# A change to a kernel

A Trainium2 kernel in raw Bass. Each change is traced through the code before it is run; then its result is given, and at the end why.

## The inputs

From the reference program:

~~~python
D_MODEL = 2048
BATCH = 1
SEQ = 256
DEPTH = 1
POOL_WINDOWS = (2, 4, 8, 16)
POOL_GROUP = D_MODEL // 8
POOL_WIDTH = POOL_GROUP * len(POOL_WINDOWS)
ATTN_HEADS = 16
ATTN_KV_HEADS = 4
ATTN_HEAD_DIM = 64
ATTN_WINDOW = 128
ATTN_BLOCK = 128
Q_WIDTH = ATTN_HEADS * ATTN_HEAD_DIM
KV_WIDTH = ATTN_KV_HEADS * ATTN_HEAD_DIM
RET_HEADS = 4
RET_KEY_DIM = 256
RET_VALUE_DIM = 512
RET_CHUNK = 128
RQK_WIDTH = RET_HEADS * RET_KEY_DIM
RV_WIDTH = RET_HEADS * RET_VALUE_DIM
FFN_HIDDEN = 5632
RMS_EPS = 1e-6
N_BRANCHES = 3
IN_SPLITS = (POOL_WIDTH, Q_WIDTH, KV_WIDTH, KV_WIDTH, RQK_WIDTH, RQK_WIDTH, RV_WIDTH, RV_WIDTH)
IN_WIDTH = int(sum(IN_SPLITS))
IN_OFFSETS = tuple(int(o) for o in np.cumsum(IN_SPLITS)[:-1])
kernel_name = "hybrid_gated_pool_swa_retention_macaron"
_drawn_inputs = setup_inputs
def setup_inputs(seed: int = 0) -> dict:
    key = jax.random.key(seed)
    ks = jax.random.split(key, 32)
    f32 = jnp.float32
    def dense(k, shape, fan_in):
        return jax.random.normal(k, shape, f32) * (fan_in ** -0.5)
    def gain(k, shape):
        return 1.0 + 0.05 * jax.random.normal(k, shape, f32)
    L, D, F = DEPTH, D_MODEL, FFN_HIDDEN
    return {
        "x": jax.random.normal(ks[0], (BATCH, SEQ, D), f32),
        "ffn1_pre": gain(ks[1], (L, D)),
        "ffn1_up": dense(ks[2], (L, D, 2 * F), D),
        "ffn1_down": dense(ks[3], (L, F, D), F),
        "ffn1_post": gain(ks[4], (L, D)),
        "mix_pre": gain(ks[5], (L, D)),
        "w_in": dense(ks[6], (L, D, IN_WIDTH), D),
        "pool_w": dense(ks[7], (L, len(POOL_WINDOWS), POOL_GROUP, POOL_GROUP), POOL_GROUP),
        "pool_scale": gain(ks[8], (L, POOL_WIDTH)),
        "attn_sinks": jax.random.normal(ks[9], (L, ATTN_HEADS), f32),
        "ret_norm": gain(ks[10], (L, RV_WIDTH)),
        "w_pool_out": dense(ks[11], (L, POOL_WIDTH, D), POOL_WIDTH),
        "w_attn_out": dense(ks[12], (L, Q_WIDTH, D), Q_WIDTH),
        "w_ret_out": dense(ks[13], (L, RV_WIDTH, D), RV_WIDTH),
        "w_gate": dense(ks[14], (L, D, N_BRANCHES * D), D),
        "w_out": dense(ks[15], (L, D, D), D),
        "mix_post": gain(ks[16], (L, D)),
        "ffn2_pre": gain(ks[17], (L, D)),
        "ffn2_up": dense(ks[18], (L, D, 2 * F), D),
        "ffn2_down": dense(ks[19], (L, F, D), F),
        "ffn2_post": gain(ks[20], (L, D)),
    }
def setup_inputs(seed=0):
    import zlib
    import numpy as np
    out = dict(_drawn_inputs(seed))
    spreads = {}
    factors = {'ret_norm': 3.008, 'ffn2_post': 3.634, 'pool_scale': 3.216, 'attn_sinks': 2.86}
    for name, (base, spread) in spreads.items():
        noise = np.random.default_rng([zlib.crc32(name.encode()), seed]).standard_normal(out[name].shape)
        drawn = base * np.exp(spread * noise) if base else spread * noise
        out[name] = __import__('jax').numpy.asarray(drawn.astype(out[name].dtype))
    for name, factor in factors.items():
        out[name] = (out[name] * factor).astype(out[name].dtype)
    return out
~~~

## The kernel

This version passes the check below. Parts that the changes do not touch are left out, as marked.

~~~python
import concourse.bass as bass
from concourse import mybir
from contextlib import ExitStack
P = 128
D = 2048
SEQ = 256
MT = SEQ // P
FFN = 5632
STRIP = 512
CH = D // STRIP
SLOTS = 4
KG = 2
# ... lines 13 to 26 left out
NUP = FFN // STRIP
SECTIONS = [("up0", NUP, 2 * GD, 2), ("down0", CH // 2, 2 * GF, 2),
            ("kv", 1, GD, 1), ("heads", KVH, 4 * GD, 4), ("merge", CH, 4 * GD + 2 * GH, 6), ("out", CH // 2, 2 * GD, 2),
            ("up1", NUP, 2 * GD, 2), ("down1", CH // 2, 2 * GF, 2)]
# ... lines 31 to 74 left out
def hybrid_trunk(nc, t, out):
# ... lines 76 to 88 left out
    with ctx:
        place = {"at": 16512}
        def sb(name, shape, dt, at=None):
            size = 4
            for n in shape[1:]:
                size *= n
            if at is None:
                at = place["at"]
                place["at"] += -(-size // 32) * 32
            return nc.alloc_sbuf_tensor_at(name, shape, dt, offset=at)
# ... lines 99 to 102 left out
        w_raw = sb("w_raw", [P, SLOTS, KG * STRIP], f32)
        w_hi = sb("w_hi", [P, SLOTS, KG * STRIP], f32r)
        w_lo = sb("w_lo", [P, SLOTS, KG * STRIP], f32r)
        tmp_at = place["at"]
        gate_sb = sb("gate_sb", [P, MT, STRIP], f32)
        hid_sb = sb("hid_sb", [P, MT, STRIP], f32)
        junk = sb("junk", [P, D], f32, at=tmp_at)
        ident = sb("ident", [P, P], f32)
        dist = sb("dist", [P, 2 * P], f32)
        pre_gain = sb("pre_gain", [P, 3, KD], f32)
        ret_gain = sb("ret_gain", [P, KD], f32)
        pool_gain = sb("pool_gain", [P, KD // 2], f32)
        neg_slope = sb("neg_slope", [P, HEADS], f32)
        sink = sb("sink", [P, HEADS], f32)
        neg_sink = sb("neg_sink", [P, HEADS], f32)
        sq_pre = sb("sq_pre", [P, MT], f32)
        sq_strip = sb("sq_strip", [P, 2, MT], f32)
        sq_post = sb("sq_post", [P, 3, MT], f32)
        sq_o = sb("sq_o", [P, MT], f32)
        mean_sq = sb("mean_sq", [P, 7, MT], f32)
        rs_pre = sb("rs_pre", [P, 3, MT], f32)
# ... lines 124 to 129 stand in the diff
        den = sb("den", [P, QPK], f32)
        rden = sb("rden", [P, QPK], f32)
        r = place["at"]
        act_hi = sb("act_hi", [P, KF, SEQ], f32r, at=r)
        act_lo = sb("act_lo", [P, KF, SEQ], f32r, at=r + 4 * KF * SEQ)
        post_gain = sb("post_gain", [P, D], f32, at=r + 8 * KF * SEQ)
        assert r + 8 * KF * SEQ + 4 * D <= nc.sbuf_usable_end
        y_ffn = sb("y_ffn", [P, KD, SEQ], f32, at=x_at)
        place["at"] = r
        retT_hi = sb("retT_hi", [P, KD, SEQ], f32r)
        retT_lo = sb("retT_lo", [P, KD, SEQ], f32r)
        attT_hi = sb("attT_hi", [P, KD // 2, SEQ], f32r)
        attT_lo = sb("attT_lo", [P, KD // 2, SEQ], f32r)
# ... lines 143 to 152 left out
        o_junk = sb("o_junk", [P, STRIP], f32, at=s_at)
# ... lines 154 to 162 left out
        merged = sb("merged", [P, CH, MT, STRIP], f32, at=m_at)
        y_mix = sb("y_mix", [P, KD, SEQ], f32, at=m_at)
        assert m_at + 4 * CH * MT * STRIP <= r + 8 * KF * SEQ
        ys = [y_ffn, y_mix, y_ffn]
        acc = [[ctx.enter_context(nc.psum_tensor(f"acc{q}{m}", [P, STRIP], f32)) for m in range(MT)] for q in range(2)]
        bank = [ctx.enter_context(nc.psum_tensor(f"bank{b}", [P, STRIP], f32)) for b in range(4)]
# ... lines 169 to 185 left out
        out_landed = sem("out_landed")
        setup_done = sem("setup_done")
# ... lines 188 to 191 left out
        y_ready = sem("y_ready")
        y_scaled = sem("y_scaled")
        h_ready = sem("h_ready")
# ... lines 195 to 225 left out
        def wait_strip(eng, sec, i, n):
            eng.wait_ge(w_used, group(sec, i, n) + 1 + SLOTS)
        def wait_strip_read(eng, sec, i, k):
            eng.wait_ge(acc_read[pair_of(sec, k)], strip_in_pair(sec, i, k) + 2)
        def wait_filled(eng, piece, b, n=0):
            eng.wait_ge(filled[b], use(piece, b, n) + 1)
        def wait_read(eng, piece, b, n=0):
            eng.wait_ge(read[b], use(piece, b, n) + 2)
        def wait_rounded(eng, piece, b, n=0):
            eng.wait_ge(rounded[b], use(piece, b, n, SPLITS) + 1)
        def chunk_bank(name, c, m):
            j = MT * c + m if name == "x0" else CH * m + c
            return j % 4, j // 4
        def tile(x, k, m):
            return x[:, k:k + 4, m * P:(m + 1) * P]
        def y_of(y, c, m):
# ... lines 242 to 248 stand in the diff
                eng.wait_ge(h_ready, MT * sum(DVE_CHUNKS[:blk]) + m * on_dve + c + 1)
            else:
                eng.wait_ge(h_ready_pool, MT * sum(CH - d for d in DVE_CHUNKS[:blk]) + m * (CH - on_dve) + c - on_dve + 1)
        MEAN = {"pre0": 0, "post0": 1, "pre1": 3, "o": 4, "post1": 4 + KVH, "pre2": 6 + KVH, "post2": 7 + KVH}
        MEAN_ROW = {"pre0": 0, "post0": 1, "pre1": 2, "o": 3, "post1": 4, "pre2": 5, "post2": 6}
        AHEAD = {"down0": 0, "merge": CH // 2, "out": CH // 2 + CH, "down1": CH + CH}
        SQUARES, at = {}, 0
        for name, sets in (("pre0", 1), ("down0", CH), ("pre1", 1), ("out", CH), ("pre2", 1), ("down1", CH)):
# ... lines 257 to 266 stand in the diff
                s = n % SLOTS
                sp.wait_ge(w_split, group(sec, i, n) + 1)
                sp.dma_start(slot(s), src).then_inc(w_landed[s], 16)
            def slot(s):
                return w_raw[:, s, :].rearrange("p (kk n) -> p kk n", kk=KG)
            def load_two_blocks(sec, i, n, src0, src1):
                s, half = n % SLOTS, STRIP // 2
                sp.wait_ge(w_split, group(sec, i, n) + 1)
                sp.dma_start(slot(s)[:, :, 0:half], src0).then_inc(w_landed[s], 16)
                sp.dma_start(slot(s)[:, :, half:], src1).then_inc(block1_landed[s], 16)
            def up_loads(f):
                with sp.Fori(0, NUP) as i:
                    for n in range(2 * GD):
                        col = i * STRIP + (n // GD) * FFN
                        load(f"up{f}", i, n, up[f][n % GD][:, :, ds(col, STRIP)])
                        if f == 0 and n in (1, 3):
                            with sp.If(i < 1):
                                for c in ((1,) if n == 1 else (2, 3)):
                                    load_x(c)
            def down_loads(f):
                with sp.Fori(0, CH // 2) as i:
                    for n in range(2 * GF):
                        load(f"down{f}", i, n, down[f][n % GF][:, :, ds((2 * i + n // GF) * STRIP, STRIP)])
# ... lines 290 to 295 stand in the diff
            for n in range(GD):
                load("kv", 0, n, w_in[n][:, :, OFF_K:OFF_K + STRIP])
            with sp.Fori(0, KVH) as g:
                for n in range(4 * GD):
                    strip, k = n // GD, n % GD
                    if strip < 2:
                        off = OFF_XP if strip == 0 else OFF_RQ
                        load_two_blocks("heads", g, n, w_in[k][:, :, ds(g * PG + off, PG)],
                                        w_in[k][:, :, ds(g * PG + (off + KVH * PG), PG)])
                    else:
                        off = OFF_RV if strip == 2 else OFF_RG
                        load("heads", g, n, w_in[k][:, :, ds(g * RVD + off, STRIP)])
            with sp.Fori(0, CH) as c:
                n = 0
                for br in range(3):
                    for k in range(GD):
                        load("merge", c, n, w_gate[k][:, :, ds(c * STRIP + br * D, STRIP)])
                        n += 1
                    for k in range(GD if br == 2 else GH):
                        load("merge", c, n, w_branch[br][k][:, :, ds(c * STRIP, STRIP)])
                        n += 1
            with sp.Fori(0, CH // 2) as i:
                for n in range(2 * GD):
                    load("out", i, n, w_out[n % GD][:, :, ds((2 * i + n // GD) * STRIP, STRIP)])
# ... lines 320 to 327 stand in the diff
            def per_k_tile(v):
                return v.rearrange("(k p) -> p k", p=P)
            def on_all(v, n):
                return v.rearrange("(a n) -> a n", a=1).broadcast_to([P, n])
            ctx.enter_context(nc.allow_non_contiguous_dma(reason="a few KB of gains, one element for each partition"))
            pool.dma_start(pre_gain[:, 0, :], per_k_tile(t["ffn1_pre"][0])).then_inc(gain0_landed, 16)
            pool.memset(minus_half[:, :], -0.5).then_inc(setup_done, 1)
            pool.wait_ge(x_landed[CH - 1], 16)
            for f, name in ((1, "mix_pre"), (2, "ffn2_pre")):
                pool.dma_start(pre_gain[:, f, :], per_k_tile(t[name][0])).then_inc(consts_landed, 16)
            pool.dma_start(ret_gain[:, :], per_k_tile(t["ret_norm"][0])).then_inc(consts_landed, 16)
            pool.dma_start(pool_gain[:, :], per_k_tile(t["pool_scale"][0])).then_inc(consts_landed, 16)
            pool.dma_start(dist[:, :], t["c_dist"]).then_inc(consts_landed, 16)
            pool.dma_start(neg_slope[:, :], t["c_neg_slope"]).then_inc(consts_landed, 16)
            pool.dma_start(sink[:, :], on_all(t["attn_sinks"][0], HEADS)).then_inc(consts_landed, 16)
            pool.dma_start(post_gain[:, :], on_all(t["ffn1_post"][0], D)).then_inc(gain_landed, 16)
            pool.wait_ge(setup_done, 1)
            def rsqrt(what, dst, g=0):
                pool.wait_ge(mean_ready, MEAN[what] + g + 1)
                pool.tensor_tensor(dst, mean_sq[:, MEAN_ROW[what], :], minus_half[:, :], ALU.pow).then_inc(rs_ready, 1)
            scaled = {"n": 0}
            def residual(blk):
                for m in range(MT):
                    row = MEAN_ROW[f"post{blk}"]
                    pool.wait_ge(mean_ready, MEAN[f"post{blk}"] + m + 1)
                    pool.tensor_tensor(rs_post[:, blk, m:m + 1], mean_sq[:, row, m:m + 1], minus_half[:, m:m + 1],
# ... lines 354 to 363 stand in the diff
                        pool.wait_ge(y_scaled, scaled["n"])
                        pool.tensor_tensor(hc, hc, y, ALU.add).then_inc(h_ready_pool, 1)
            rsqrt("pre0", rs_pre[:, 0, :])
            residual(0)
            wait_strip(pool, "down0", CH // 2 - 1, 2 * GF - 1)
            pool.memset(k_pad[:, :, :, :], 0.0).then_inc(pads_zeroed, 1)
            pool.memset(v_now[:, :, :], 0.0).then_inc(pads_zeroed, 1)
            def tables(g):
                pool.dma_start(decay[:, :], t["c_decay"][g]).then_inc(tables_landed, 16)
                pool.dma_start(band[:, :], t["c_band"][g]).then_inc(tables_landed, 16)
                pool.dma_start(pool_w[:, :, :], t["pool_w"][0][g].rearrange("(k p) n -> p k n", p=P)).then_inc(tables_landed, 16)
            tables(0)
            rsqrt("pre1", rs_pre[:, 1, :])
# ... lines 377 to 388 left out
        def _(pe):
            def products(sec, i, n, hi, lo, kt, k, first, last, tiles=range(MT)):
# ... lines 391 to 396 left out
                for kk in range(KG):
                    for m in tiles:
                        xh = hi[:, kt + kk, m * P:(m + 1) * P]
                        xl = lo[:, kt + kk, m * P:(m + 1) * P]
                        wh = w_hi[:, s, kk * STRIP:(kk + 1) * STRIP]
                        wl = w_lo[:, s, kk * STRIP:(kk + 1) * STRIP]
# ... lines 403 to 407 left out
                elif last:
                    mm.then_inc(tile0_done, 1)
            def tile_by_tile(groups, between={}):
                product, ns = groups
                for m in range(MT):
                    for j, n in enumerate(ns):
                        product(n, (m,))
                        if (m, j) in between:
                            between[m, j]()
# ... lines 417 to 426 left out
            def transpose_h(blk, c, m):
                if blk == 0:
                    pe.wait_ge(x_landed[c], 16)
                else:
                    wait_h(pe, blk - 1, m, c)
                transpose_chunk(f"x{blk}", c, m, h[:, m, c * STRIP:(c + 1) * STRIP])
# ... lines 433 to 446 left out
                    claim(f"hidden{f}", m, p)
                    for k in range(4):
                        last = transpose(bank[m][:, k * P:(k + 1) * P], hid_sb[:, m, k * P:(k + 1) * P])
                    last.then_inc(filled[m], 1)
            def head(product, i, transpose_piece):
                def pieces(*cs):
                    def do():
                        if i is None:
                            for c in cs:
                                transpose_piece(c, 1)
                        else:
                            with pe.If(i < 1):
# ... lines 459 to 465 stand in the diff
                        with pe.If(i > final - 1):
                            for c in (0, 1):
                                transpose_piece(c, 0)
                tile_by_tile((product, range(total - SLOTS, total)), {(1, SLOTS - 2): pieces})
            def swiglu(f):
                with pe.Fori(0, NUP) as i:
                    def product(n, tiles=range(MT)):
                        k = n % GD
                        if n < GD:
                            wait_xT(f"x{2 * f}", k, tiles)
                        products(f"up{f}", i, n, xT_hi, xT_lo, KG * k, n // GD, k == 0, k == GD - 1, tiles)
                    if f == 1:
                        head(product, i, lambda c, m: transpose_h(2, c, m))
                    for n in range(SLOTS if f == 1 else 0, 2 * GD):
# ... lines 480 to 488 stand in the diff
                with pe.Fori(0, CH // 2) as i:
                    def product(n, tiles=range(MT)):
                        k = n % GF
                        if k == GF - 2 and tiles[0] == 0:
                            for m in range(MT):
                                wait_read(pe, f"hidden{f}", m, NUP - 1)
                        products(f"down{f}", i, n, act_hi, act_lo, KG * k, n // GF, k == 0, k == GF - 1, tiles)
                    for n in range(2 * GF - SLOTS):
                        product(n)
                        if n == SLOTS:
                            with pe.If(i < 1):
                                hidden_transposes(f, NUP - 1)
                    tail(product, 2 * GF, i, CH // 2 - 1, (lambda c, m: transpose_h(1, c, m)) if f == 0 else None)
            pe.sem_inc(w_used, SLOTS)
            for b in range(4):
                pe.sem_inc(read[b], 1)
# ... lines 505 to 512 stand in the diff
            def kv_product(n, tiles=range(MT)):
                wait_xT("x1", n, tiles)
                products("kv", 0, n, xT_hi, xT_lo, KG * n, 0, n == 0, n == GD - 1, tiles)
            head(kv_product, None, lambda c, m: transpose_h(1, c, m))
            for n in range(SLOTS, GD):
                kv_product(n)
            def k_transposes():
                wait_strip_read(pe, "kv", 0, 0)
                for b in range(4):
                    m, odd = b % 2, b // 2
                    claim("k", b)
                    for g in range(KVH):
# ... lines 525 to 545 left out
            def scores(g, m):
                piece, w = f"score{m}", P * (m + 1)
                per_bank = STRIP // w
# ... lines 549 to 649 left out
            with pe.Fori(0, CH) as c:
                n = 0
                for br in range(3):
# ... lines 653 to 667 left out
                    def product(n, tiles=range(MT)):
                        k = n - start
                        products("merge", c, n, *branch[br], KG * k, 2 * br + 1, k == 0, k == ng - 1, tiles)
                    for k in range(ng - SLOTS if br == 2 else ng):
                        product(start + k)
                    if br == 2:
                        tail(product, 4 * GD + 2 * GH, c, CH - 1, transpose_merged)
# ... lines 675 to 677 left out
            with pe.Fori(0, CH // 2) as i:
                def product(n, tiles=range(MT)):
# ... lines 680 to 683 left out
                head(product, i, transpose_merged)
                for n in range(SLOTS, 2 * GD - SLOTS):
                    product(n)
                tail(product, 2 * GD, i, CH // 2 - 1, lambda c, m: transpose_h(2, c, m))
# ... lines 688 to 691 left out
        def _(act):
            def round_group(sec, i, n):
                ahead = n + SLOTS
                def round_it(block1=None):
                    s = n % SLOTS
                    act.wait_ge(w_landed[s], group_landed(sec, i, ahead))
                    if block1 is not None:
                        act.wait_ge(block1_landed[s], block1)
                    act.wait_ge(w_used, group(sec, i, ahead) + 1)
                    act.activation(w_hi[:, s, :], w_raw[:, s, :], ACT.Copy).then_inc(w_rounded, 1)
                if sec == "kv" and ahead >= GD:
                    round_it(block_landed(0, ahead - GD))
                elif sec == "heads" and ahead >= 4 * GD:
# ... lines 705 to 708 left out
                elif sec == "heads" and two_blocks(ahead):
# ... lines 710 to 712 left out
            def transposed_hi(name, c, m, gain):
                b, n = chunk_bank(name, c, m)
                wait_filled(act, name, b, n)
                if gain is None:
                    last = act.activation(tile(xT_hi, 4 * c, m), four(bank[b][:, :]), ACT.Copy)
                else:
                    for k in range(4):
                        last = act.activation(xT_hi[:, 4 * c + k, m * P:(m + 1) * P], bank[b][:, k * P:(k + 1) * P],
                                              ACT.Copy, scale=gain[:, 4 * c + k:4 * c + k + 1])
                last.then_inc(rounded[b], 1)
            def tail(sec, i, total, final, tile0, strip_done, name, gain):
                tile0()
                round_group(sec, i, total - 4)
                round_group(sec, i, total - 3)
                with act.If(i > final - 1):
                    transposed_hi(name, 0, 0, gain)
                round_group(sec, i, total - 2)
                strip_done()
                with act.If(i < final):
                    round_group(sec, i, total - 1)
            def boundary(sec, total, final, name, gain):
                transposed_hi(name, 1, 0, gain)
                round_group(sec, final, total - 1)
                for c in (2, 3):
                    transposed_hi(name, c, 0, gain)
                for c in range(CH):
                    transposed_hi(name, c, 1, gain)
# ... lines 740 to 743 left out
            def hidden_hi(f, p):
                for m in range(MT):
                    wait_filled(act, f"hidden{f}", m, p)
                    act.activation(act_hi[:, ds(4 * p, 4), m * P:(m + 1) * P],
                                   bank[m][:, :].rearrange("p (k n) -> p k n", n=P), ACT.Copy).then_inc(rounded[m], 1)
            def output_square(sec, i, k, m):
                act.wait_ge(squares, SQUARES[sec] + i * 2 * MT + k * MT + m + 1)
                act.activation(junk[:, 0:STRIP], acc[pair_of(sec, k)][m][:, :], ACT.Square,
                               accum_out=sq_strip[:, k, m:m + 1]).then_inc(squares, 1)
            def output_strips(sec, i, ng, name, gain, hook=None):
                for n in range(2 * ng - SLOTS):
# ... lines 755 to 759 left out
                    if hook is not None and n == SLOTS:
# ... lines 761 to 767 left out
                if name is not None:
                    tail(sec, i, 2 * ng, CH // 2 - 1, tile0, strip_done, name, gain)
# ... lines 770 to 777 left out
            def swiglu(f):
# ... lines 779 to 794 left out
                            pair = pair_of(sec, 0)
                            for m in range(MT):
                                last = act.activation(gate_sb[:, m, :], acc[pair][m][:, :], ACT.Silu,
                                                      scale=rs_pre[:, 2 * f, m:m + 1])
                            last.then_inc(acc_read[pair], 1)
                with act.Fori(0, CH // 2) as i:
                    def hook():
                        with act.If(i < 1):
                            hidden_hi(f, NUP - 1)
                    if f == 0:
                        output_strips("down0", i, GF, "x1", pre_gain[:, 1, :], hook)
                    else:
                        output_strips("down1", i, GF, None, None, hook)
# ... lines 808 to 813 stand in the diff
                    transposed_hi("x0", c, m, pre_gain[:, 0, :])
                if c < 2:
                    for n in (2 * c, 2 * c + 1):
                        round_group("up0", 0, n - SLOTS)
            for c in range(CH):
                act.wait_ge(x_landed[c], 16)
            act.wait_ge(consts_landed, 16 * NCONST)
            swiglu(0)
            boundary("down0", 2 * GF, CH // 2 - 1, "x1", pre_gain[:, 1, :])
# ... lines 823 to 829 stand in the diff
                for b in (0, 1):
                    wait_filled(act, "k", b)
                    act.activation(kT[:, 0, :, b * P:(b + 1) * P], bank[b][:, :].rearrange("p (g n) -> p g n", n=P),
                                   ACT.Copy).then_inc(read[b], 1)
            def ret_hi(g):
                for half in range(2):
                    wait_filled(act, "ret", half, g)
                    for kk in range(2):
                        k = g * 4 + (2 * half + kk)
                        last = act.activation(retT_hi[:, ds(k, 1), :].rearrange("p a n -> p (a n)"),
                                              bank[half][:, kk * SEQ:(kk + 1) * SEQ], ACT.Copy, scale=ret_gain[:, ds(k, 1)])
                    last.then_inc(rounded[half], 1)
            def strip_out(g, n, k, func):
# ... lines 843 to 855 left out
            def att_hi(g, m):
                wait_filled(act, f"pv{m}", 1, g)
                act.activation(attT_hi[:, ds(2 * g, 2), m * P:(m + 1) * P],
                               bank[1][:, 0:2 * P].rearrange("p (k n) -> p k n", n=P), ACT.Copy).then_inc(rounded[1], 1)
            with act.Fori(0, KVH) as g:
                for n in range(4 * GD):
# ... lines 862 to 867 left out
                    if n == 7:
                        strip_out(g, n, 0, ACT.Copy)
                    if n == 8:
                        wait_filled(act, "q", 0, g)
                        act.activation(qT[:, :, :].rearrange("p k n -> p (k n)"), bank[0][:, :], ACT.Copy,
                                       scale=DH ** -0.5).then_inc(read[0], 1)
                    if n == 10:
                        wait_filled(act, "pool", 1, g)
                        for kk in range(2):
                            last = act.activation(poolT_hi[:, ds(2 * g + kk, 1), :].rearrange("p a n -> p (a n)"),
                                                  bank[1][:, kk * SEQ:(kk + 1) * SEQ], ACT.Copy,
# ... lines 879 to 882 left out
                    if n == 14:
                        wait_filled(act, "probT1", 2, g)
                        act.activation(pT[:, 0:2, :].rearrange("p h n -> p (h n)"), bank[2][:, :], ACT.Copy).then_inc(read[2], 1)
                    if n == 16:
                        att_hi(g, 1)
                    if n == 17:
                        wait_filled(act, "rq", 0, g)
                        act.activation(rqT[:, :, :].rearrange("p k n -> p (k n)"), bank[0][:, :], ACT.Copy).then_inc(read[0], 1)
                    if n == 18:
                        exps(g, 0)
                    if n == 21:
                        wait_filled(act, "probT0", 2, g)
                        act.activation(pT[:, :, 0:P], bank[2][:, :].rearrange("p (h n) -> p h n", n=P), ACT.Copy).then_inc(read[2], 1)
                    if n == 23:
                        strip_out(g, n, 2, ACT.Copy)
# ... lines 898 to 913 left out
                            ret_hi(KVH - 1)
                    if n in (7, 19, 31):
                        k = (7, 19, 31).index(n)
                        wait_strip(act, "merge", c, n)
                        if k:
                            wait_strip_read(act, "merge", c, 2 * k - 1)
                        pair = pair_of("merge", 2 * k)
                        for m in range(MT):
                            last = act.activation(gate_sb[:, m, :], acc[pair][m][:, :], ACT.Sigmoid,
                                                  scale=rs_pre[:, 1, m:m + 1])
                        last.then_inc(acc_read[pair], 1)
                tail("merge", c, NM, CH - 1, lambda: None, lambda: None, "merged", None)
            boundary("merge", NM, CH - 1, "merged", None)
# ... lines 927 to 938 stand in the diff
            def link(ins, i=0, per=0):
                step["n"] += 1
                ins.then_inc(dve_step, 1)
                dve.wait_ge(dve_step, step["base"] + i * per + step["n"])
            def rest_group(sec, i, n):
                s = n % SLOTS
                dve.wait_ge(w_rounded, group(sec, i, n + SLOTS) + 1)
                dve.tensor_tensor(w_lo[:, s, :], w_raw[:, s, :], w_hi[:, s, :].bitcast(f32), ALU.subtract).then_inc(w_split, 1)
            def transposed_lo(name, c, m, gain):
                b, n = chunk_bank(name, c, m)
                wait_rounded(dve, name, b, n)
                if gain is None:
                    last = dve.tensor_tensor(tile(xT_lo, 4 * c, m), four(bank[b][:, :]),
                                             tile(xT_hi, 4 * c, m).bitcast(f32), ALU.subtract)
                else:
                    for k in range(4):
                        cols = slice(m * P, (m + 1) * P)
                        last = dve.scalar_tensor_tensor(xT_lo[:, 4 * c + k, cols], bank[b][:, k * P:(k + 1) * P],
                                                        gain[:, 4 * c + k:4 * c + k + 1], xT_hi[:, 4 * c + k, cols].bitcast(f32),
                                                        ALU.mult, ALU.subtract)
                last.then_inc(read[b], 1)
# ... lines 960 to 967 left out
                dve.wait_ge(sq_added, MT * (blk * CH + 2 * i + k) + m + 1)
                dve.tensor_tensor(sq_post[:, blk, m:m + 1], sq_post[:, blk, m:m + 1], sq_strip[:, k, m:m + 1],
                                  ALU.add).then_inc(sq_added, 1)
            def output_y(blk, sec, i, k, m):
                c = 2 * i + k
                return dve.tensor_tensor(y_of(ys[blk], c, m), four(acc[pair_of(sec, k)][m][:, :]),
                                         four(post_gain[:, ds(c * STRIP, STRIP)]), ALU.mult)
            def output_mean(blk, m):
                scale = 1.0 if blk == 1 else 4.0
                dve.wait_ge(sq_added, MT * (CH * (blk + 1) - 1) + m + 2)
                dve.tensor_scalar(mean_sq[:, MEAN_ROW[f"post{blk}"], m:m + 1], sq_post[:, blk, m:m + 1], scale / D,
                                  scale * EPS, ALU.mult, ALU.add).then_inc(mean_ready, 1)
# ... lines 980 to 985 stand in the diff
            def output_strips(blk, sec, i, ng, name, gain, hook=None):
                final = CH // 2 - 1
                for n in range(2 * ng - SLOTS):
                    if n == ng - 1:
                        wait_strip(dve, sec, i, n)
                        for m in range(MT):
                            add_squares(blk, sec, i, 0, m)
                            last = output_y(blk, sec, i, 0, m)
                        last.then_inc(acc_read[pair_of(sec, 0)], 1)
                    rest_group(sec, i, n)
                    if hook is not None and n == SLOTS:
                        hook()
                dve.wait_ge(tile0_done, AHEAD[sec] + i + 1)
                add_squares(blk, sec, i, 1, 0)
                with dve.If(i > final - 1):
                    output_mean(blk, 0)
                output_y(blk, sec, i, 1, 0).then_inc(y_ready, 1)
                with dve.If(i > final - 1):
                    updates(blk, 0)
                if name is not None:
                    rest_group(sec, i, 2 * ng - 4)
                    rest_group(sec, i, 2 * ng - 3)
                    with dve.If(i > final - 1):
                        transposed_lo(name, 0, 0, gain)
                    rest_group(sec, i, 2 * ng - 2)
                else:
                    with dve.If(i < final):
                        for n in range(2 * ng - SLOTS, 2 * ng - 1):
                            rest_group(sec, i, n)
                wait_strip(dve, sec, i, 2 * ng - 1)
# ... lines 1016 to 1029 stand in the diff
                    transposed_lo(name, c, 1, gain)
            def input_mean(blk):
                dve.wait_ge(squares, SQUARES[f"pre{blk}"] + MT + 1)
                dve.tensor_scalar(mean_sq[:, MEAN_ROW[f"pre{blk}"], :], sq_pre[:, :], 1.0 / D, EPS, ALU.mult, ALU.add).then_inc(mean_ready, 1)
            def swiglu(f):
                sec = f"up{f}"
                with dve.Fori(0, NUP) as i:
                    for n in range(2 * GD):
                        rest_group(sec, i, n)
                        if n == SLOTS:
                            with dve.If(i < 1):
                                input_mean(2 * f)
                            with dve.If(i > 0):
# ... lines 1043 to 1050 left out
                with dve.Fori(0, CH // 2) as i:
# ... lines 1052 to 1054 left out
                    if f == 0:
                        output_strips(0, "down0", i, GF, "x1", pre_gain[:, 1, :], hook)
                    else:
                        output_strips(2, "down1", i, GF, None, None, hook)
# ... lines 1059 to 1061 left out
            for c in range(CH):
                for m in range(MT):
                    transposed_lo("x0", c, m, pre_gain[:, 0, :])
                if c < 2:
                    for n in (2 * c, 2 * c + 1):
                        rest_group("up0", 0, n - SLOTS)
            dve.wait_ge(consts_landed, 16 * NCONST)
            swiglu(0)
            boundary("down0", 2 * GF, CH // 2 - 1, "x1", pre_gain[:, 1, :], 0)
            for n in range(GD):
                rest_group("kv", 0, n)
# ... lines 1073 to 1078 left out
            for m in range(MT):
# ... lines 1080 to 1082 left out
                last = dve.tensor_scalar(v_sb[:, m, :], kv[:, KVH * DH:STRIP], rs_pre[:, 1, m:m + 1], None, ALU.mult)
# ... lines 1084 to 1100 left out
            def biased_scores(g, m):
                w = P * (m + 1)
                per_bank = STRIP // w
# ... lines 1104 to 1118 left out
            def probabilities(g, m):
                w = P * (m + 1)
                dve.wait_ge(exp_done, 2 * g + (1 if m == 1 else 2))
                link(dve.tensor_tensor(den[:, :], den[:, :], sink_exp[:, :], ALU.add), g, LINKS)
                link(dve.reciprocal(rden[:, :], den[:, :]), g, LINKS)
                for hd in range(QPK):
                    last = dve.tensor_scalar(s_sb[:, hd, 0:w], s_sb[:, hd, 0:w], rden[:, hd:hd + 1], None, ALU.mult)
                last.then_inc(prob_ready, 1)
            def att_lo(g, m):
                wait_rounded(dve, f"pv{m}", 1, g)
                hi = attT_hi[:, ds(2 * g, 2), m * P:(m + 1) * P].bitcast(f32)
                dve.tensor_tensor(attT_lo[:, ds(2 * g, 2), m * P:(m + 1) * P],
                                  bank[1][:, 0:2 * P].rearrange("p (k n) -> p k n", n=P), hi, ALU.subtract).then_inc(read[1], 1)
            step["base"], step["n"] = step["base"] + step["n"], 0
            with dve.Fori(0, KVH) as g:
                dve.wait_ge(sink_negated, 1)
# ... lines 1135 to 1140 stand in the diff
                            k_odd()
                        with dve.If(g > 0):
                            ret_lo(before(g, KVH))
                    if n == 8:
                        wait_filled(dve, "window", 2, g)
                        dve.tensor_copy(winT[:, :, :].rearrange("p k n -> p (k n)"), bank[2][:, :]).then_inc(read[2], 1)
                    if n == 10:
                        biased_scores(g, 1)
                        maxima(g, 1)
                        wait_rounded(dve, "pool", 1, g)
                        for kk in range(2):
                            last = dve.scalar_tensor_tensor(poolT_lo[:, ds(2 * g + kk, 1), :].rearrange("p a n -> p (a n)"),
                                                            bank[1][:, kk * SEQ:(kk + 1) * SEQ], pool_gain[:, ds(2 * g + kk, 1)],
# ... lines 1154 to 1161 stand in the diff
                    if n == 15:
                        wait_strip(dve, "heads", g, n)
                        pair = pair_of("heads", 1)
                        wait_filled(dve, "window", 2, g)
                        for m in range(MT):
                            last = dve.tensor_scalar(gate_sb[:, m, :], acc[pair][m][:, :], rs_pre[:, 1, m:m + 1], None, ALU.mult)
                        last.then_inc(acc_read[pair], 1)
                    if n == 16:
                        biased_scores(g, 0)
                        att_lo(g, 1)
                        maxima(g, 0)
                    if n == 17:
                        wait_filled(dve, "rk", 3, g)
# ... lines 1175 to 1179 left out
                    if n == 19:
                        probabilities(g, 0)
# ... lines 1182 to 1206 left out
            with dve.Fori(0, CH) as c:
                for n in range(NM - SLOTS):
                    rest_group("merge", c, n)
# ... lines 1210 to 1222 left out
                rest_group("merge", c, NM - 4)
                rest_group("merge", c, NM - 3)
                with dve.If(c > CH - 2):
                    transposed_lo("merged", 0, 0, None)
                rest_group("merge", c, NM - 2)
                wait_strip(dve, "merge", c, NM - 1)
                gated(c, 2, 1).then_inc(acc_read[pair_of("merge", 5)], 1)
                with dve.If(c < CH - 1):
                    rest_group("merge", c, NM - 1)
# ... lines 1232 to 1274 left out
~~~

## The check

Each version is built for the chip and then run in the instruction-level simulator with its race detector on. The run must end, and the outputs must be finite and agree with the reference within bounds. A version can fail by a data race, a semaphore race, a deadlock, NaN or inf, wrong values, a read of memory that it has not written, or a refusal by the build. The simulator fills memory that was never written with NaN and refuses most reads of bytes that still belong to an earlier tile. The race detector takes semaphore waits and drains, with what follows from them, as order. Queue order serves between TensorE's matmuls and transposes, except in the row-tile case below; on another engine it does not order a compute instruction's write after an earlier compute instruction's read, whatever the distance. It also counts as data races, when nothing orders them, two engines on one PSUM bank and 32-partition quadrant, reads included; two matmuls from different row tiles of one tiling mode into one bank and quadrant; and two Pool instructions in which different Q7 cores both read or both write the same 16 partitions, the cores being counted from each operand's start partition. A wait on an engine's compute instruction covers its earlier compute instructions. Most reads of SBUF or PSUM bytes last written under another tensor's name are refused, padding included.

## Change 1, to the kernel above

~~~diff
--- before.py
+++ after.py
@@ -124,6 +124,7 @@
         rs_post = sb("rs_post", [P, 3, MT], f32)
         rs_o = sb("rs_o", [P, MT], f32)
         minus_half = sb("minus_half", [P, MT], f32)
+        warm = sb("warm", [P, 1], f32)
         neg_max = sb("neg_max", [P, QPK], f32)
         sink_arg = sb("sink_arg", [P, QPK], f32)
         sink_exp = sb("sink_exp", [P, QPK], f32)
@@ -242,7 +243,7 @@
             return y[:, ds(4 * c, 4), m * P:(m + 1) * P]
         def four(ap):
             return ap.rearrange("p (k n) -> p k n", n=P)
-        DVE_CHUNKS = (2, 2, 3)
+        DVE_CHUNKS = (3, 3, CH)
         def wait_h(eng, blk, m, c):
             on_dve = DVE_CHUNKS[blk]
             if c < on_dve:
@@ -257,10 +258,11 @@
             SQUARES[name], at = at, at + sets * MT
         NCONST = 7
         block = ctx.enter_context(nc.Block())
-        def store(eng, m, c):
-            wait_h(eng, 2, m, c)
-            eng.dma_start(out[0][m * P:(m + 1) * P, c * STRIP:(c + 1) * STRIP],
-                          h[:, m, c * STRIP:(c + 1) * STRIP]).then_inc(out_landed, 16)
+        def wait_last_y(eng, blk, m):
+            if m == 0:
+                eng.wait_ge(y_ready, (blk + 1) * CH // 2)
+            else:
+                wait_strip_read(eng, ("down0", "out", "down1")[blk], CH // 2 - 1, 1)
         @block.sync
         def _(sp):
             def load(sec, i, n, src):
@@ -290,6 +292,10 @@
             def load_x(c):
                 cols = slice(c * STRIP, (c + 1) * STRIP)
                 sp.dma_start(h[:, :, cols], t["x"][0].rearrange("(m p) n -> p m n", p=P)[:, :, cols]).then_inc(x_landed[c], 16)
+            def store(m, c):
+                wait_h(sp, 2, m, c)
+                sp.dma_start(out[0][m * P:(m + 1) * P, c * STRIP:(c + 1) * STRIP],
+                             h[:, m, c * STRIP:(c + 1) * STRIP]).then_inc(out_landed, 16)
             load_x(0)
             up_loads(0)
             down_loads(0)
@@ -320,8 +326,8 @@
             up_loads(1)
             down_loads(1)
             for m in range(MT):
-                for c in range(DVE_CHUNKS[2]):
-                    store(sp, m, c)
+                for c in range(CH):
+                    store(m, c)
             sp.wait_ge(out_landed, 16 * MT * CH)
         @block.gpsimd
         def _(pool):
@@ -354,10 +360,8 @@
                                        ALU.pow).then_inc(rs_ready, 1)
                     pool.wait_ge(rs_ready, MEAN[f"post{blk}"] + m + 1)
                     for c in range(DVE_CHUNKS[blk], CH):
-                        if c == CH - 1 and m == 0:
-                            pool.wait_ge(y_ready, (blk + 1) * CH // 2)
-                        elif c == CH - 1:
-                            wait_strip_read(pool, ("down0", "out", "down1")[blk], CH // 2 - 1, 1)
+                        if c == CH - 1:
+                            wait_last_y(pool, blk, m)
                         hc, y = four(h[:, m, c * STRIP:(c + 1) * STRIP]), tile(ys[blk], 4 * c, m)
                         scaled["n"] += 1
                         pool.tensor_scalar(y, y, rs_post[:, blk, m:m + 1], None, ALU.mult).then_inc(y_scaled, 1)
@@ -459,7 +463,7 @@
                                 for c in cs:
                                     transpose_piece(c, 1)
                     return do
-                tile_by_tile((product, range(SLOTS)), {(0, SLOTS - 2): pieces(0, 1), (0, SLOTS - 1): pieces(2, 3)})
+                tile_by_tile((product, range(SLOTS)), {(0, SLOTS - 1): pieces(0, 1), (1, 0): pieces(2, 3)})
             def tail(product, total, i, final, transpose_piece):
                 def pieces():
                     if transpose_piece is not None:
@@ -480,9 +484,8 @@
                         product(n)
                         if f == 0 and n < 2:
                             with pe.If(i < 1):
-                                for c in ((1,) if n == 0 else (2, 3)):
-                                    for m in range(MT):
-                                        transpose_h(0, c, m)
+                                for m in range(MT):
+                                    transpose_h(0, n + 2, m)
                         if n == SLOTS:
                             with pe.If(i > 0):
                                 hidden_transposes(f, before(i, NUP))
@@ -505,8 +508,9 @@
             for q in range(2):
                 pe.sem_inc(acc_read[q], 1)
             pe.wait_ge(ident_landed, 16)
-            for m in range(MT):
-                transpose_h(0, 0, m)
+            for c in (0, 1):
+                for m in range(MT):
+                    transpose_h(0, c, m)
             swiglu(0)
             for c in (2, 3):
                 transpose_h(1, c, 0)
@@ -808,6 +812,8 @@
             act.sem_inc(squares, 1)
             act.sem_inc(o_squares, 1)
             act.dma_start(ident[:, :], t["c_ident"]).then_inc(ident_landed, 16)
+            act.wait_ge(setup_done, 1)
+            act.activation(warm[:, :], minus_half[:, 0:1], ACT.Copy)
             act.wait_ge(gain0_landed, 16)
             for c in range(CH):
                 for m in range(MT):
@@ -823,7 +829,7 @@
             for n in range(GD):
                 round_group("kv", 0, n)
                 if n == 2:
-                    for c in (1, 3):
+                    for c in (DVE_CHUNKS[0] - 1, CH - 1):
                         wait_h(act, 0, 1, c)
                     input_squares(1)
             def k_even():
@@ -927,12 +933,9 @@
             with act.Fori(0, CH // 2) as i:
                 output_strips("out", i, GD, "x2", pre_gain[:, 2, :])
             boundary("out", 2 * GD, CH // 2 - 1, "x2", pre_gain[:, 2, :])
-            for c in (1, 3):
+            for c in (DVE_CHUNKS[1] - 1, CH - 1):
                 wait_h(act, 1, 1, c)
             swiglu(1)
-            for m in range(MT):
-                for c in range(DVE_CHUNKS[2], CH):
-                    store(act, m, c)
         @block.vector
         def _(dve):
             step = {"base": 0, "n": 0}
@@ -980,6 +983,8 @@
             def updates(blk, m):
                 dve.wait_ge(rs_ready, MEAN[f"post{blk}"] + m + 1)
                 for c in range(DVE_CHUNKS[blk]):
+                    if c == CH - 1:
+                        wait_last_y(dve, blk, m)
                     hc = four(h[:, m, c * STRIP:(c + 1) * STRIP])
                     dve.scalar_tensor_tensor(hc, tile(ys[blk], 4 * c, m), rs_post[:, blk, m:m + 1], hc,
                                              ALU.mult, ALU.add).then_inc(h_ready, 1)
@@ -1016,14 +1021,17 @@
                 add_squares(blk, sec, i, 1, 1)
                 with dve.If(i > final - 1):
                     output_mean(blk, 1)
+                    if name is not None:
+                        transposed_lo(name, 1, 0, gain)
                 output_y(blk, sec, i, 1, 1).then_inc(acc_read[pair_of(sec, 1)], 1)
                 with dve.If(i < final):
                     rest_group(sec, i, 2 * ng - 1)
             def boundary(sec, total, final, name, gain, blk=None):
-                transposed_lo(name, 1, 0, gain)
+                if blk is None:
+                    transposed_lo(name, 1, 0, gain)
+                rest_group(sec, final, total - 1)
                 if blk is not None:
                     updates(blk, 1)
-                rest_group(sec, final, total - 1)
                 for c in (2, 3):
                     transposed_lo(name, c, 0, gain)
                 for c in range(CH):
@@ -1135,6 +1143,8 @@
                 wait_strip_read(dve, "kv", 0, 0)
                 link(dve.tensor_copy(v_now[:, :, DH:2 * DH], v_sb[:, :, ds(g * DH, DH)]), g, LINKS)
                 for n in range(4 * GD):
+                    if n == 12:
+                        probabilities(g, 1)
                     rest_group("heads", g, n)
                     if n == 3:
                         with dve.If(g < 1):
@@ -1154,8 +1164,6 @@
                                                             poolT_hi[:, ds(2 * g + kk, 1), :].rearrange("p a n -> p (a n)").bitcast(f32),
                                                             ALU.mult, ALU.subtract)
                         last.then_inc(read[1], 1)
-                    if n == 12:
-                        probabilities(g, 1)
                     if n == 14:
                         wait_filled(dve, "probT1", 3, g)
                         dve.tensor_copy(pT[:, 2:4, :].rearrange("p h n -> p (h n)"), bank[3][:, :]).then_inc(read[3], 1)
~~~

### Trace

1. Hunks in order.
 - `warm` [P,1] f32 is allocated.
 - `DVE_CHUNKS` goes from (2,2,3) to (3,3,4), moving chunk 2 of blocks 0 and 1 and chunk 3 of block 2 to the Vector engine. It touches `h`, `ys`, `h_ready` and `h_ready_pool`.
 - `store` moves inside the SP body, and `wait_last_y` is new (`y_ready`, `acc_read`).
 - SP stores all 8 pieces. Pool calls `wait_last_y`.
 - `head` moves its pieces to (0,3) and (1,0).
 - x0 transposes on PE are now c=0,1 before `swiglu(0)`, c=2 after n=0 and c=3 after n=1.
 - ACT gains a wait on `setup_done` and a copy to `warm`. Its `wait_h` chunks change, and its stores go.
 - `updates` calls `wait_last_y` at c=3.
 - `transposed_lo(name, 1, 0)` moves into the last trip, ahead of `output_y(…1, 1)`. `boundary` puts `rest_group` before `updates(blk, 1)`.
 - `probabilities(g, 1)` moves ahead of `rest_group(…12)`.

2. `warm`. It adds 32 bytes in front of `r`. Some allocations are left out, so the total cannot be formed exactly; the growth is small. The input is `minus_half[:, 0:1]`, written by `pool.memset(minus_half…).then_inc(setup_done, 1)`. ACT waits for 1 first, and Pool's own later wait for 1 matches a single increment. Nothing printed reads `warm`. An SBUF-to-SBUF Copy is a legal ScalarE operation.

3. `wait_h` counts. Block 0, m=1, c=2 gives h_ready 0+3+2+1=6, the last of 2*3. Pool c=3, m=1 gives 0+1+0+1=2. Block 1 starts at 6 and 2, block 2 at 12 and 4. Block 2, m=1, c=3 gives 12+4+3+1=20 = 6+6+8. Every wait has its increment, and one engine increments each semaphore.

4. Does the Vector engine read y of chunk 2 before its own write has landed? Queue order gives no such order: the Trainium skill's Vector engine page says the DRAIN does not make a same-engine read after write safe. Chunk 2 is i=1, k=0, written by `output_y(blk, sec, i, 0, m)` before `output_mean(blk, m)`. That mean increments `mean_ready`, Pool waits for it and increments `rs_ready`, and `updates` waits for that. A wait on `output_mean` covers the earlier `output_y`. This holds for m=0 and m=1.

5. Chunk 3 in block 2. For m=0, `y_ready` must reach (3*4)//2=6. `output_y(…1, 0).then_inc(y_ready, 1)` fires twice a block, and the sixth stands just before `updates(2, 0)` in the last trip. For m=1 the wait is on `acc_read` at strip_in_pair+2. With the initial `pe.sem_inc(acc_read[q], 1)`, that is the value after this last `output_y`. The call `updates(2, 1)` is in lines left out. It was already needed for chunks 0 to 2; its exact place is not visible.

6. The other side of the moved chunks is `h`. Block 2 chunk 3 was last written by Pool in block 1. PE waited on `wait_h(pe, 1, m, 3)` before the x2 transpose, and the Vector engine waited on `rounded` after it, so the write is ordered. ACT's squares read h: `input_mean` waits on `squares`. PE's reads of h precede matmuls that the Vector engine waits for. ACT now waits for c = 2 and 3 at m=1, the last of each counter, before squares and before `swiglu(1)`.

7. `y_ffn` lies at `x_at` and appears to share bytes with an xT tensor of the same [P, KD, SEQ] layout (the xT lines are left out). Chunk c of tile m is overwritten only after PE has waited for h of that same chunk and tile, hence after y was read. The early `transposed_lo(…1, 0)` touches chunk 1 tile 0, while the following `output_y` writes chunk 3 tile 1: disjoint.

8. Can the early `transposed_lo(name, 1, 0)` hang? It waits for ACT's `transposed_hi(name, 1, 0)`, which is in ACT's `boundary`. ACT first rounds total-4 to total-2. Each needs PE's use and a load whose raw slot was split four groups ago. ACT then runs `strip_done()`, partly left out, needing the last strip. PE issues transposes (0,0) and (1,0) after product total-2 of tile 1. They need h_ready from `updates(blk, 0)`, which precedes this point. PE then finishes total-1. The only printed consumers of the delayed `output_y(…1, 1)` are Pool's m=1 chunk 3 and the acc pair's next user; the post-gain reload is in lines left out. None feeds ACT before that rounding, so no cycle closes. The double call is avoided by `if blk is None:`; merge passes none, and down0 passes 0. The call for "out" is left out.

9. `rest_group(sec, final, total - 1)` before `updates(blk, 1)` needs ACT's round of total-1, which follows `transposed_hi(name, 1, 0)` and PE's last product. Neither needs tile 1 of h. `w_lo` slot 3 is rewritten only after `w_used`, through `w_rounded`.

10. `head`. For kv, products 0 to 3 of tile 0 need chunks 0 and 1 and group 3, all supplied by step 9. Then PE transposes (0,1) and (1,1), after `updates(blk, 1)`. Product 0 of tile 1 needs chunk 0 only (KG=2, four k tiles a chunk), already transposed. Then come (2,1) and (3,1), which groups 4 to 7 need. ACT and the Vector engine take tile 1 in order 0,1,2,3, so chunk 0 is not behind chunks 2 and 3. Banks c, use 1, are claimed after c, use 0, is read. Out and up1 follow the same pattern under `If(i < 1)`.

11. x0. Banks are 2c+m mod 4: c=0,1 fill all four, c=2 claims 0,1 and c=3 claims 2,3. SP sends `load_x(1)` after two weight loads and 2,3 after four, which fit the four slots. ACT rounds groups 0,1 after chunk 0, then 2,3 after chunk 1. Product 0 needs group 0, then chunk 2 is filled; product 1 needs group 1, then chunk 3. ACT's order matches without a cycle.

12. Stores. SP issues 2*4 DMAs and waits for 16*2*4=128, the full count, so sharing one semaphore is harmless: a total counts every engine's part. The Trainium skill's DMA page ties landing to the full increment. Each source is ordered by `wait_h(sp, 2, m, c)`.

13. `probabilities(g, 1)` before `rest_group(…12)`. It waits on `exp_done` 2g+1 from `exps(g, 1)`, whose line on ACT is left out, between n=10 and n=14. The withheld split is group 16. PE can still use groups up to 14, and SP's load of group 18 needs only group 14's split. ACT's rounds up to n=14 therefore proceed, so any place in that gap is reachable. The two `link` calls keep their static order, as no other link stands between.

14. The remaining `residual(2)` still computes rs_post and increments `rs_ready` with no chunk loop. Pool's reload of the post gain after blocks 0 and 1 still follows its chunk 3 wait on `acc_read`, since Pool keeps that chunk there.

15. Weighing. No printed line breaks an order or a count. The riskiest new access is the Vector read of y chunk 3 in `updates(2, m)`, closed by `if c == CH - 1: wait_last_y(dve, blk, m)`. The most exposed wait is the early `transposed_lo(name, 1, 0)`, closed by PE's transposes standing before its last product. The forecast is a pass, with some doubt left for the unseen `strip_done` and "out" call.

Verdict before the run: it passes the check (chance of passing: 88 in 100).

### Result

The version passed the check.

## Why change 1 passed

A near version failed with a data race:

~~~text
RaceCondition: Single-core race (core 0)
READ(y_ffn_84) without proper synchronization with prior op WRITE(y_ffn_84) which is DVE instruction #1350, but this READ is only synchronized with DVE instructions through #1349.
Prior Instruction I-9829 : DVE TensorTensor out=[dt.float32@y_ffn_84_set:R[DVE_tmp_9845][[4096, 128], [256, 4], [1, 128]]] in=[dt.float32@acc00_set:[[512, 128], [1, 512]], dt.float32@post_gain_83_set:R[DVE_tmp_9837][[2048, 128], [1, 512]]] op=AluOpType.mult  update:S[y_ready]++1
[cut]
~~~

From that version to this one:

~~~diff
--- before.py
+++ after.py
@@ -259,4 +259,9 @@
         NCONST = 7
         block = ctx.enter_context(nc.Block())
+        def wait_last_y(eng, blk, m):
+            if m == 0:
+                eng.wait_ge(y_ready, (blk + 1) * CH // 2)
+            else:
+                wait_strip_read(eng, ("down0", "out", "down1")[blk], CH // 2 - 1, 1)
         @block.sync
         def _(sp):
@@ -356,8 +361,6 @@
                     pool.wait_ge(rs_ready, MEAN[f"post{blk}"] + m + 1)
                     for c in range(DVE_CHUNKS[blk], CH):
-                        if m == 0 and c == CH - 1:
-                            pool.wait_ge(y_ready, (blk + 1) * CH // 2)
-                        elif c == CH - 1:
-                            wait_strip_read(pool, ("down0", "out", "down1")[blk], CH // 2 - 1, 1)
+                        if c == CH - 1:
+                            wait_last_y(pool, blk, m)
                         hc, y = four(h[:, m, c * STRIP:(c + 1) * STRIP]), tile(ys[blk], 4 * c, m)
                         scaled["n"] += 1
@@ -981,4 +984,6 @@
                 dve.wait_ge(rs_ready, MEAN[f"post{blk}"] + m + 1)
                 for c in range(DVE_CHUNKS[blk]):
+                    if c == CH - 1:
+                        wait_last_y(dve, blk, m)
                     hc = four(h[:, m, c * STRIP:(c + 1) * STRIP])
                     dve.scalar_tensor_tensor(hc, tile(ys[blk], 4 * c, m), rs_post[:, blk, m:m + 1], hc,
~~~

The easiest break is chunk 3 of block 2. `DVE_CHUNKS = (3, 3, CH)` gives it to the Vector engine, which also writes it: in the last trip `output_y(blk, sec, i, 1, 0).then_inc(y_ready, 1)` comes after `output_mean(blk, 0)` and just before `updates(blk, 0)`. The wait on `rs_ready` goes back through Pool to `output_mean`, so it covers everything up to the mean and not the `output_y` behind it. What closes the gap is `if c == CH - 1: wait_last_y(dve, blk, m)`: for m=0 it waits for `y_ready` 3*4//2 = 6, the sixth increment. Tile 1 uses the `acc_read` wait.

The near version lacks that call in `updates`. Its message fits: the unsynchronised write #1350 is a Vector multiply of `acc00` and `post_gain` that increments `y_ready`, and the read is ordered only through #1349, likely `output_mean`. The reader is cut off; likely it is the `scalar_tensor_tensor` on chunk 3 in `updates(2, 0)`, since blocks 0 and 1 leave chunk 3 to Pool, which had its wait in both versions.

The deciding rule is in the Trainium skill's Vector engine page: issue order does not make a same-engine read after write safe. The message enforces the same.

The trace in hindsight. The forecast was right. Steps 4 and 5 decided it: chunk 2 is covered by the mean, chunk 3 is not and needs `wait_last_y`. Recounted: `y_ready` 6, `h_ready` 20 = 6+6+8, `out_landed` 16*2*4 = 128.

Steps 5, 6, 7, 8, 13 and 14 rested partly on left-out lines: the `updates(2, 1)` call, the places `m_at` and `x_at`, `strip_done`, the Vector engine's "merge" and "out" boundary calls (step 8 states the first as if it were printed), `exps(g, 1)` and the reload of the post gain. The pass settles these doubts for the checker: no cycle, race or overlap there. It does not settle a chip run.

To carry over. When work moves from another engine onto the engine that produced its input, check that a wait covers the last producing instruction itself; a round trip started by an instruction issued before that write does not cover it.
